# A change to a kernel

A Trainium2 kernel in Tile. Each change is traced through the code before it is run; then its result is given, and at the end why.

## The inputs

From the reference program:

~~~python
D_MODEL = 1024
BATCH = 1
SEQ = 512
DEPTH = 1
CHUNK = 64
Q_BLOCK = 128
NORM_EPS = 1e-5
POOL_WIDTH = D_MODEL // 2
POOL_WINDOWS = (2, 4, 8, 16)
POOL_GROUPS = len(POOL_WINDOWS)
POOL_GROUP_DIM = POOL_WIDTH // POOL_GROUPS
DIFF_HEADS = 4
DIFF_HEAD_DIM = 64
DIFF_V_DIM = 2 * DIFF_HEAD_DIM
DIFF_WIDTH = DIFF_HEADS * DIFF_V_DIM
QK_WIDTH = DIFF_HEADS * 2 * DIFF_HEAD_DIM
MIX_WIDTH = POOL_WIDTH + DIFF_WIDTH
IN_WIDTH = POOL_WIDTH + 2 * QK_WIDTH + DIFF_WIDTH
ROT_DIM = DIFF_HEAD_DIM // 4
ROPE_THETA = 500000.0
MEM_LEN = 256
X_HEADS = 4
X_HEAD_DIM = D_MODEL // X_HEADS
N_EXPERTS = 32
TOP_K = 4
D_EXPERT = D_MODEL
SWIGLU_ALPHA = 1.702
SWIGLU_LIMIT = 7.0
EXPERT_BLOCK = 128
HEAD_DIM = 64
RWKV_HEADS = 12
RWKV_WIDTH = RWKV_HEADS * HEAD_DIM
DECAY_LORA = 64
ICLR_LORA = 64
GATE_LORA = 128
ATTN_GROUPS = ((128, 1), (512, 4), (2048, 16))
HEADS_PER_GROUP = 4
ATTN_HEADS = HEADS_PER_GROUP * len(ATTN_GROUPS)
ATTN_WIDTH = ATTN_HEADS * HEAD_DIM
ATTN_BLOCK = 128
def setup_inputs(seed=0):
    out = dict(first_inputs(seed))
    for name, value in second_inputs(seed + 1).items():
        if name != "x":
            out[name + "_2"] = value
    return out
def setup_inputs(seed=0):
    import zlib
    import numpy as np
    out = dict(_drawn_inputs(seed))
    spreads = {}
    factors = {'lambda_k2': 5.774,
     'xattn_norm_g': 8.0,
     'mem_norm_g': 6.171,
     'b_gu': 32.221,
     'b_down': 35.615,
     'g_post_mix_2': 3.784,
     'w2_2': 8.0,
     'lnx_w_2': 4.282,
     'lnx_b_2': 8.0,
     'g_pre_ffn_2': 2.891,
     'g_post_ffn_2': 3.934,
     'ffn_norm_g': 4.378,
     'b_router': 6.622}
    for name, (base, spread) in spreads.items():
        noise = np.random.default_rng([zlib.crc32(name.encode()), seed]).standard_normal(out[name].shape)
        drawn = base * np.exp(spread * noise) if base else spread * noise
        out[name] = __import__('jax').numpy.asarray(drawn.astype(out[name].dtype))
    for name, factor in factors.items():
        out[name] = (out[name] * factor).astype(out[name].dtype)
    return out
~~~

## The kernel

This version passes the check below. Parts that the changes do not touch are left out, as marked.

~~~python
import math
from contextlib import ExitStack
import ml_dtypes
import numpy as np
import concourse.bass as bass
import concourse.tile as tile
from concourse import mybir
from concourse.masks import make_identity
F32 = mybir.dt.float32
F32R = mybir.dt.float32r
BF16 = mybir.dt.bfloat16
I32 = mybir.dt.int32
# ... lines 13 to 17 left out
DRAM = bass.MemoryType.DRAM
S = 512
D = 1024
NT = 4
KD = 8
M = 256
E = 32
# ... lines 25 to 55 left out
def _consts():
# ... lines 57 to 65 left out
    cnt = np.stack([1.0 / np.minimum(np.arange(1, 17), w).astype(np.float32) for w in (2, 4, 8, 16)])
# ... lines 67 to 174 left out
def run(gen):
    for _ in gen:
        pass
class K:
    def __init__(self, tc, I, out, ctx):
        self.tc, self.nc, self.I, self.out, self.ctx = tc, tc.nc, I, out, ctx
        self.const = ctx.enter_context(tc.tile_pool(name="const", bufs=1))
        self.res = ctx.enter_context(tc.tile_pool(name="res", bufs=1))
        self.vecs = self.const.tile([128, NVEC], F32, name="vecs")
        self.ident = self.const.tile([128, 128], F32, name="ident")
        self.ones = self.const.tile([128, 512], F32, name="ones")
        self.xres = self.res.tile([128, NT, D], F32, name="xres")
        self.psp = ctx.enter_context(tc.tile_pool(name="psp", bufs=8, space=PSUM))
        self.dp = ctx.enter_context(tc.tile_pool(name="dp", bufs=1, space=DRAM))
# ... lines 189 to 191 left out
    def pool(self, c, name, **kw):
        return c.enter_context(self.tc.tile_pool(name=name, bufs=1, reuse_waits="tile", **kw))
# ... lines 194 to 198 left out
    def t(self, name, dt=F32, n=512):
        return self.tp.tile([128, 512], dt, tag="t", name=name, bufs=self.b_t)[:, :n]
    def bank(self):
        return self.psp.tile([128, 512], F32, tag="ps", name="ps")
    def small(self, name, shape, dt=F32, bufs=2):
        return self.mp.tile(shape, dt, tag=name, name=name, bufs=bufs)
    def load_consts(self):
        nc = self.nc
        for tt in range(NT):
# ... lines 208 to 211 left out
        self.mhalf = self.const.tile([128, NT], F32, name="mhalf")
# ... lines 213 to 226 left out
        hi = self.wp.tile([128, self.wide], F32R, tag="whi", name="whi", bufs=self.b_hl)
        lo = self.wp.tile([128, self.wide], F32R, tag="wlo", name="wlo", bufs=self.b_hl)
# ... lines 229 to 231 left out
    def weights(self, aps, n=None, ahead=1):
        q, i = [], 0
        for j in range(len(aps)):
            while i < len(aps) and i <= j + ahead:
                q.append(self.weight(aps[i], n))
                i += 1
            if self.bg is not None:
                self.bg(1.0)
            yield q.pop(0)
    def after(self, f):
        self.later.append(f)
    def run_later(self):
        fs, self.later = self.later, []
        for f in fs:
            f()
    def start(self, gen):
        self.active.append(gen)
        self.advance(gen)
# ... lines 250 to 254 left out
    def step(self):
        for gen in list(self.active):
            self.advance(gen)
    def drain(self):
        while self.active:
            self.step()
# ... lines 261 to 264 left out
        nc.tensor.matmul(ps, ah, bh, start=first, stop=False)
        nc.tensor.matmul(ps, ah, bl, start=False, stop=False)
        nc.tensor.matmul(ps, al, bh, start=False, stop=last)
# ... lines 268 to 270 left out
        for hi, lo in self.weights(wchunks, n, ahead):
# ... lines 272 to 282 left out
    def gemm_N(self, wchunks, x, ntt, evac, n=512, kk=2, tail=1, ahead=1):
        nc = self.nc
        pss = [self.bank() for _ in range(ntt)]
        nch = len(wchunks)
        held = []
        def part(c, hi, lo, tt):
            ts = slice(tt * 128, tt * 128 + 128)
# ... lines 290 to 294 left out
        for c, (hi, lo) in enumerate(self.weights(wchunks, kk * n, ahead)):
# ... lines 296 to 302 left out
        for tt in range(ntt):
# ... lines 304 to 309 left out
    def split(self, hi, lo, src, scale=None):
# ... lines 311 to 317 left out
    def square(self, ss, i, x):
        junk = self.small("junk", [128, 512], BF16, 1)
        self.nc.scalar.activation(out=junk, in_=x, func=AF.Square, accum_out=ss[:, i:i + 1])
    def sums(self):
        return self.small("ss", [128, 2], F32, 8)
# ... lines 323 to 329 left out
    def norm(self, xs, tt, eps, ev, ss=None):
        if ss is None:
            ss = self.sums()
# ... lines 333 to 337 left out
    def scale(self, r):
        dg = self.t("dg", n=128)
        self.nc.vector.tensor_scalar_mul(out=dg, in0=self.ident, scalar1=r)
        return dg
    def turn(self, terms, tt, ev):
        pss = []
        for kq in range(2):
            ps = self.bank()
            for k in range(4):
                c = slice(k * 128, k * 128 + 128)
                for i, (xs, dg) in enumerate(terms):
                    self.nc.tensor.matmul(ps[:, c], xs[kq][:, c], dg, start=i == 0, stop=i == len(terms) - 1)
            pss.append(ps)
        yield
        yield from ev(tt, pss)
    def halves(self, pool, nt, tag="h"):
        hi = [pool.tile([128, 4, nt * 128], F32R, tag=tag, name="hh", bufs=4) for _ in range(2)]
        lo = [pool.tile([128, 4, nt * 128], F32R, tag=tag, name="hl", bufs=4) for _ in range(2)]
        return hi, lo, (lambda k: hi[k // 4][:, k % 4, :], lambda k: lo[k // 4][:, k % 4, :])
    def evac_norm(self, hi, lo, a, b=None):
        nc = self.nc
        def f(tt, pss):
            ts = slice(tt * 128, tt * 128 + 128)
# ... lines 361 to 373 left out
    def x_half(self, tt, hf):
        return self.xres[:, tt, hf * 512:(hf + 1) * 512]
    def x_halves(self, tt):
        return [self.x_half(tt, hf) for hf in range(2)]
    def add_res(self, tt, ps, c0, n=512):
        x = self.xres[:, tt, c0:c0 + n]
        self.nc.vector.tensor_tensor(out=x, in0=x, in1=ps, op=ALU.add)
    def phase1(self):
        nc, tc, I = self.nc, self.tc, self.I
# ... lines 383 to 388 left out
        hi, lo, h = self.halves(hp, NT)
        ev = self.evac_norm(hi, lo, self.vec("attn_norm_g", 0, 8))
        for tt in range(NT):
            self.start(self.norm(self.x_halves(tt), tt, 1e-5, ev))
            self.step()
        self.drain()
        memt = []
        for tt in range(2):
# ... lines 397 to 401 left out
        def pool_evac(g, ps):
# ... lines 403 to 421 left out
            def product():
                ps2 = self.bank()
                nc.tensor.matmul(ps2, wpool[:, g * 128:(g + 1) * 128], mx, start=True, stop=True)
                mixh[g], mixl[g] = self.t("mixh", F32R), self.t("mixl", F32R)
                self.split(mixh[g], mixl[g], ps2, self.vec("pool_scale", g))
# ... lines 427 to 458 left out
        for tt in range(2):
            ss = self.sums()
# ... lines 461 to 469 left out
        at = lambda name, n=512: ap.tile([128, 512], F32, tag="at", name=name, bufs=16)[:, :n]
# ... lines 471 to 483 left out
        ev = self.evac_norm(mhi, mlo, self.vec("mem_norm_g", 0, 8))
        for tt in range(2):
            self.start(self.turn([(memn[tt], self.ident)], tt, ev))
        self.drain()
# ... lines 488 to 513 left out
        def scores(hh, qb):
            n = (qb + 1) * 128
            es, rs = [], []
# ... lines 517 to 546 left out
        def values(hh, aT):
            po = self.bank()
            ss = p.tile([128, NT], F32, tag="dss", name="dss", bufs=2)
# ... lines 550 to 572 left out
        ss = [self.sums() for _ in range(NT)]
        def first(tt, ps):
# ... lines 575 to 597 left out
        hi, lo, h = self.halves(hp, NT)
        ev = self.evac_norm(hi, lo, self.vec("xattn_norm_g", 0, 8))
        def last(tt, ps):
# ... lines 601 to 604 left out
        self.drain()
# ... lines 606 to 630 left out
    def phase2(self, cx, ox, c3, h):
        nc, I = self.nc, self.I
# ... lines 633 to 696 left out
        run(self.gemm_N([I["w_co"][1, c] for c in range(4)], o, NT, lambda tt, ps: self.start(self.route(tt, ps)), tail=3))
        self.drain()
        cx.close()
        self.route_end()
    def route_begin(self):
        nc, I = self.nc, self.I
        self.r = r = {}
        self.cx = ExitStack()
        xp = self.pool(self.cx, "xg", side="right")
        self.xg = [xp.tile([128, D], F32, name=f"xg{j}") for j in range(3)]
# ... lines 707 to 710 left out
        self.cr = ExitStack()
# ... lines 712 to 716 left out
        nc.vector.tensor_tensor(out=wr, in0=wr, in1=self.vec("ffn_norm_g", 0, 8).unsqueeze(2).to_broadcast([128, 8, E]), op=ALU.mult)
        r["wr"] = wr
        r["br"] = p.tile([128, E], F32, name="br")
        nc.scalar.dma_start(out=r["br"], in_=I["b_router"][0].partition_broadcast(128))
        r["bd"] = p.tile([32, D], F32, name="bd")
        nc.scalar.dma_start(out=r["bd"], in_=I["b_down"])
        r["gb"] = [self.t("gb") for _ in range(2)]
        for hf in range(2):
            nc.scalar.dma_start(out=r["gb"][hf], in_=I["rows"][0, hf * 512:(hf + 1) * 512].partition_broadcast(128))
# ... lines 726 to 728 left out
        r["list"] = None
        self.h3d = self.dp.tile([S, D], F32, name="h3d")
        self.gov = self.const.tile([128, NT, E], F32, name="gov")
        self.cmax_i = self.const.tile([128, 1], I32, name="cmax_i")
        self.tok_i = self.const.tile([128, E], I32, name="tok_i")
        self.tok_f = self.const.tile([128, E], F32, name="tok_f")
        self.gate = self.const.tile([128, E], F32, name="gate")
    def route(self, tt, ps):
        nc, tc = self.nc, self.tc
        p, r = self.rp, self.r
        self.add_res(tt, ps, 512)
        x = self.xres[:, tt, :]
        ss = self.sums()
        for hf in range(2):
            self.square(ss, hf, self.x_half(tt, hf))
        rs = self.rstd(ss, 1e-5)
        yield
        xT = [self.t("rxT") for _ in range(2)]
        for kq in range(2):
            ps = self.bank()
            for k in range(4):
                c = (kq * 4 + k) * 128
                nc.tensor.transpose(ps[:, k * 128:(k + 1) * 128], x[:, c:c + 128], self.ident)
            if kq:
                nc.scalar.copy(xT[kq], ps)
            else:
                nc.vector.tensor_copy(xT[kq], ps)
        yield
        pl = self.bank()[:, :E]
        for k in range(KD):
            nc.tensor.matmul(pl, xT[k // 4][:, (k % 4) * 128:(k % 4) * 128 + 128], r["wr"][:, k, :], start=k == 0, stop=k == KD - 1)
        for hf in range(2):
            h3 = self.t("h3")
            nc.vector.scalar_tensor_tensor(out=h3, in0=self.x_half(tt, hf), scalar=rs, in1=r["gb"][hf],
                                           op0=ALU.mult, op1=ALU.mult)
            nc.sync.dma_start(out=self.h3d[tt * 128:(tt + 1) * 128, hf * 512:(hf + 1) * 512], in_=h3)
        yield
        lg = p.tile([128, E], F32, tag="lg", name="lg", bufs=2)
        nc.vector.scalar_tensor_tensor(out=lg, in0=pl, scalar=rs, in1=r["br"], op0=ALU.mult, op1=ALU.add)
# ... lines 768 to 774 left out
        oneh = V[:, :, 2, :]
        nc.vector.tensor_tensor(out=oneh, in0=self.iota[:, :E].unsqueeze(1).to_broadcast([128, 4, E]),
                                in1=ef.unsqueeze(2).to_broadcast([128, 4, E]), op=ALU.is_equal)
        nc.vector.tensor_reduce(out=mask, in_=oneh.rearrange("p k e -> p e k"), axis=AX.X, op=ALU.add)
# ... lines 779 to 782 left out
        nc.scalar.activation(out=gt, in_=top[:, 0:4], func=AF.Exp, bias=gs, accum_out=gsum)
# ... lines 784 to 786 left out
        for t2 in range(tt):
            nc.tensor.matmul(pr, self.ones[:, 0:128], r["mask"][:, t2], start=False, stop=t2 == tt - 1)
        nc.vector.reciprocal(out=gsum, in_=gsum)
        nc.vector.tensor_scalar_mul(out=gt, in0=gt, scalar1=gsum)
        nc.vector.tensor_scalar_mul(out=V[:, :, 0, :], in0=oneh, scalar1=r["tokid"][:, tt:tt + 1])
        nc.vector.tensor_tensor(out=V[:, :, 1, :], in0=oneh, in1=gt.unsqueeze(2).to_broadcast([128, 4, E]), op=ALU.mult)
        yield
        tmk = p.tile([128, 4, E], F32, tag="tmk", name="tmk", bufs=2)
        nc.vector.tensor_tensor(out=tmk, in0=oneh, in1=pr.unsqueeze(1).to_broadcast([128, 4, E]), op=ALU.mult)
        nc.vector.tensor_reduce(out=rk, in_=tmk, axis=AX.X, op=ALU.add)
        sl = self.t("slots")
        nc.vector.tensor_tensor(out=sl.rearrange("p (k s) -> p k s", k=4), in0=self.iota[:, :128].unsqueeze(1).to_broadcast([128, 4, 128]),
                                in1=rk.unsqueeze(2).to_broadcast([128, 4, 128]), op=ALU.is_equal)
        yield
        if r["list"] is None:
            r["list"] = self.bank()
        pl = r["list"][:, :3 * E]
# ... lines 804 to 806 left out
    def route_end(self):
# ... lines 808 to 810 left out
        pl = r["list"]
# ... lines 812 to 817 left out
        self.gather(0)
        self.gather(1)
    def gather(self, e):
        self.nc.gpsimd.indirect_dma_start(
            out=self.xg[e % 3], out_offset=None, in_=self.h3d[:, :],
            in_offset=bass.IndirectOffsetOnAxis(ap=self.tok_i[:, e:e + 1], axis=0),
            bounds_check=S - 1, oob_is_err=False)
    def route_rest(self):
# ... lines 826 to 828 left out
        for tt in range(NT):
            nc.tensor.matmul(pc, self.ones[:, 0:128], r["mask"][:, tt], start=tt == 0, stop=tt == NT - 1)
        cmax = p.tile([128, 1], F32, name="cmax")
        nc.vector.tensor_reduce(out=cmax, in_=pc, axis=AX.X, op=ALU.max)
        nc.vector.tensor_copy(self.cmax_i, cmax)
# ... lines 834 to 837 left out
        for tt in range(NT):
            nc.vector.tensor_reduce(out=gd[:, tt], in_=G[:, tt].rearrange("p k e -> p e k"), axis=AX.X, op=ALU.add)
        pt = self.bank()
        for tt in range(NT):
            nc.tensor.transpose(pt[0:E, tt * 128:(tt + 1) * 128], gd[:, tt], self.ident)
        gT = self.t("gT")[0:E]
        nc.scalar.copy(gT, pt[0:E])
        for tt in range(NT):
            nc.vector.tensor_tensor(out=G[:, tt], in0=G[:, tt], in1=ovm[:, tt].unsqueeze(2).to_broadcast([128, 4, E]), op=ALU.mult)
            nc.vector.tensor_reduce(out=self.gov[:, tt], in_=G[:, tt].rearrange("p k e -> p e k"), axis=AX.X, op=ALU.add)
        for tt in range(NT):
            for hf in range(2):
                ps = self.bank()
                nc.tensor.matmul(ps, gT[:, tt * 128:(tt + 1) * 128], r["bd"][:, hf * 512:hf * 512 + 512], start=True, stop=True)
                self.add_res(tt, ps, hf * 512)
        self.cr.close()
    def ada(self):
        nc, I = self.nc, self.I
        p = self.mp
        c2 = p.tile([128, KD], F32, name="c2")
        nc.scalar.dma_start(out=c2, in_=I["c2"])
        cs = p.tile([128, KD], F32, name="cs")
        nc.scalar.activation(out=cs, in_=c2, func=AF.Silu)
        self.mod = self.const.tile([128, 48], F32, name="mod")
        self.gg = [[self.const.tile([128, 512], F32, name=f"gg{a}{b}") for b in range(2)] for a in range(2)]
        return self.ada_steps(cs)
    def ada_steps(self, cs):
        nc, I = self.nc, self.I
        p = self.mp
        for cc in range(6):
            acc = p.tile([128, 1024], F32, tag="acc", name="acc", bufs=1)
            for k in range(KD):
# ... lines 870 to 873 left out
                else:
                    nc.scalar.mul(raw, raw, cs[:, k:k + 1])
# ... lines 876 to 878 left out
            for j in range(8):
                nc.tensor.matmul(ps[:, j:j + 1], acc[:, j * 128:(j + 1) * 128], self.ones[:, 0:1], start=True, stop=True)
            nc.vector.tensor_tensor(out=self.mod[:, cc * 8:(cc + 1) * 8], in0=ps[:, 0:8], in1=self.vec("b_ada_2", cc * 8, 8), op=ALU.add)
            if cc % 3 == 2:
                a = cc // 3
                for hf in range(2):
                    br = self.t("brow")[0:1]
                    c0 = cc * 1024 + hf * 512
                    nc.scalar.dma_start(out=br, in_=I["b_ada"][:, c0:c0 + 512])
                    ps = self.bank()
                    nc.tensor.matmul(ps, self.ones[:, 0:128], acc[:, hf * 512:hf * 512 + 512], start=True, stop=False)
                    nc.tensor.matmul(ps, self.ones[0:1, 0:128], br, start=False, stop=True)
                    gp = self.t("gp")
                    nc.scalar.dma_start(out=gp, in_=I["rows"][2 + a, hf * 512:(hf + 1) * 512].partition_broadcast(128))
                    nc.vector.tensor_tensor(out=self.gg[a][hf], in0=ps, in1=gp, op=ALU.mult)
            yield 1.0
    def stage_a(self):
        with ExitStack() as c:
            self.pools(c, "A", 28, 4, 3)
            self.bg = Fill(self.ada())
            self.phase2(*self.phase1())
# ... lines 900 to 964 stand in the diff
        for c in range(4):
            cs = slice(c * 512, c * 512 + 512)
            raw = self.t("braw")
            for r0 in (0, 32):
                nc.scalar.dma_start(out=raw[r0:r0 + 32], in_=I["b_gu"][:, cs])
            nc.scalar.copy(bhl[:, cs], raw[0:64])
            nc.gpsimd.tensor_tensor(out=bhl[32:64, cs], in0=raw[32:64], in1=bhl[32:64, cs], op=ALU.subtract)
        sel = xp.tile([64, E], F32R, name="bsel")
        nc.vector.tensor_tensor(out=sel[0:32], in0=self.ident[0:32, 0:32], in1=self.ident[0:32, 32:64], op=ALU.add)
        nc.vector.tensor_tensor(out=sel[32:64], in0=self.ident[32:64, 32:64], in1=self.ident[32:64, 0:32], op=ALU.add)
        self.bhl, self.bsel = bhl, sel
    def bias_mm(self, ps, e, c0):
        self.nc.tensor.matmul(ps, self.bsel[:, e:e + 1].to_broadcast([64, 128]), self.bhl[:, c0:c0 + 512],
                              start=False, stop=True)
    def phase4(self):
        nc, tc, I = self.nc, self.tc, self.I
        p = self.mp
        def xT(e):
            x = self.xg[e % 3]
            hi = [self.t("xTh", F32R) for _ in range(2)]
            lo = [self.t("xTl", F32R) for _ in range(2)]
            for b in range(2):
                ps = self.bank()
                for k in range(4):
# ... lines 989 to 996 stand in the diff
                    kk = 2 * c + k
                    xs = slice((kk % 4) * 128, (kk % 4) * 128 + 128)
                    a = (x[0][kk // 4][:, xs], x[1][kk // 4][:, xs])
                    for g, ps in enumerate(pss):
                        nc.tensor.matmul(ps, a[0], hi[:, k, g], start=kk == 0, stop=False)
                        nc.tensor.matmul(ps, a[0], lo[:, k, g], start=False, stop=False)
# ... lines 1003 to 1011 stand in the diff
            nc.vector.tensor_scalar_min(out=g_, in0=pss[0], scalar1=7.0)
            nc.vector.tensor_scalar(out=u_, in0=pss[1], scalar1=7.0, scalar2=-7.0, op0=ALU.min, op1=ALU.max)
            nc.scalar.activation(out=g_, in_=g_, func=AF.Silu, scale=1.702)
            nc.vector.scalar_tensor_tensor(out=h, in0=u_, scalar=1.0, in1=g_, op0=ALU.add, op1=ALU.mult)
            return h
        def hT(h):
            hi, lo = self.t("hTh", F32R), self.t("hTl", F32R)
            ps = self.bank()
            for k in range(4):
# ... lines 1021 to 1029 stand in the diff
            for g in range(2):
                hi, lo = self.t("yh", F32R), self.t("yl", F32R)
                gate = self.gate[:, e:e + 1]
                if e == E - 1:
                    self.split(hi, lo, py[g], gate)
                else:
                    y = self.t("y")
                    nc.scalar.activation(out=y, in_=py[g], func=AF.Copy, scale=gate)
                    nc.scalar.copy(hi, y)
# ... lines 1039 to 1091 stand in the diff
        nc.vector.scalar_tensor_tensor(out=a, in0=self.mod[:, scale * 8:scale * 8 + 8], scalar=1.0, in1=self.vec(gname, 0, 8),
# ... lines 1093 to 1131 stand in the diff
        DP = self.dp
        t4 = lambda name: sp.tile([128, 1024], F32, tag="t4", name=name, bufs=self.b_t4)
        self.dAM = DP.tile([8, 128, 12, 64], F32, name="dAM")
        self.dMR = DP.tile([8, 128, 12, 64], F32, name="dMR")
        self.dBK = DP.tile([8, 128, 6, 128], F32, name="dBK")
        self.dV = DP.tile([8, 128, 6, 128], F32, name="dV")
        self.dR = DP.tile([8, 128, 6, 64], F32, name="dR")
        self.dN = DP.tile([12, 8, 64, 64], F32, name="dN")
        self.dG = DP.tile([6, 128, 512], F32, name="dG")
        self.dBV = DP.tile([6, 128, 512], F32, name="dBV")
        strict, incl = self.cst(sp, "strict"), self.cst(sp, "incl")
# ... lines 1143 to 1163 left out
        def shift_evac(j, ps):
            f = order[j]
            t = self.t("sh")
            nc.scalar.activation(out=t, in_=ps, func=AF.Copy, scale=omu[:, f:f + 1])
# ... lines 1168 to 1170 left out
        gemm = Fill(self.gemm_T([I["w_sh"][j] for j in range(20)], h, KD, S, shift_evac))
# ... lines 1172 to 1176 left out
        def take(f):
            used.append(f)
            return P.pop(f)
# ... lines 1180 to 1183 left out
        nc.scalar.activation(out=pg, in_=pg, func=AF.Tanh, scale=0.5)
        nc.vector.tensor_scalar(out=pg, in0=pg, scalar1=0.5, scalar2=0.5, op0=ALU.mult, op1=ALU.add)
        W = {}
        def lora(q):
            fs = slice(q * 128, q * 128 + 128)
            ps = self.bank()
            nc.tensor.matmul(ps, wa2[0:64, fs], wa[0:64], start=True, stop=True)
            w = self.t("w")
            nc.scalar.activation(out=w, in_=ps, func=AF.Tanh, bias=hw0[:, q:q + 1], scale=0.5)
            ps = self.bank()
            nc.tensor.matmul(ps, wa2[64:128, fs], wa[64:128], start=True, stop=True)
            a = self.t("a")
            nc.scalar.activation(out=a, in_=ps, func=AF.Tanh, bias=ha0[:, q:q + 1], scale=0.5)
            ps = self.bank()
            nc.tensor.matmul(ps, g2[:, fs], pg, start=True, stop=True)
            gt = self.t("gt")
            nc.scalar.copy(gt, ps)
            nc.sync.dma_start(out=self.dG[q], in_=gt)
            nc.vector.tensor_scalar(out=a, in0=a, scalar1=0.5, scalar2=0.5, op0=ALU.mult, op1=ALU.add)
            nc.scalar.activation(out=w, in_=w, func=AF.Exp, scale=cdec, bias=bdec)
# ... lines 1204 to 1209 left out
            nc.vector.tensor_copy(self.PC[:, q, :].unsqueeze(2), P3[:, :, 63:64])
# ... lines 1211 to 1227 left out
        def operands(q, kk):
            a, Pc, iP = W.pop(q)
# ... lines 1230 to 1243 left out
            for h2 in range(2):
                r = slice(64 * h2, 64 * h2 + 64)
# ... lines 1246 to 1264 left out
        def tokens(q, src, dst):
            nat = t4("nat")
            for b in range(2):
                ps = self.bank()
                for c in range(4):
                    cc = (b * 4 + c) * 128
                    nc.tensor.transpose(ps[:, c * 128:(c + 1) * 128], src[:, cc:cc + 128], self.ident)
                nc.scalar.copy(nat[:, b * 512:(b + 1) * 512], ps)
            nc.sync.dma_start(out=dst[:, :, q, :].rearrange("c p t -> p c t"), in_=nat.rearrange("p (c t) -> p c t", c=8))
        def products(q, AR, BK):
# ... lines 1275 to 1279 left out
            for h2 in range(2):
                own = slice(64 * h2, 64 * h2 + 64)
                oth = slice(64 - 64 * h2, 128 - 64 * h2)
                nc.gpsimd.tensor_copy(AM4[own, :, h2], AR4[own, :, 0, :])
                for b in range(2):
# ... lines 1285 to 1290 left out
                    cs = slice(b * 4, b * 4 + 4)
                    bc = lambda m, r: m[r].unsqueeze(1).to_broadcast([m[r].shape[0], 4, 64])
                    nc.vector.tensor_tensor(out=MR4[:, cs, h2], in0=p4[:, :, 1, :], in1=bc(incl, slice(0, 128)), op=ALU.mult)
                    nc.vector.tensor_tensor(out=AM4[oth, cs, h2], in0=p4[oth, :, 0, :], in1=bc(strict, oth), op=ALU.mult)
                    nc.vector.tensor_tensor(out=NT3[own, cs], in0=p4[own, :, 0, :], in1=bc(strict, own), op=ALU.mult)
            for h2 in range(2):
                own = slice(64 * h2, 64 * h2 + 64)
                nc.sync.dma_start(out=self.dN[2 * q + h2].rearrange("c s t -> s c t"), in_=NT3[own])
            for src, dst in ((MR4, self.dMR), (AM4, self.dAM)):
                nc.sync.dma_start(out=dst[:, :, 2 * q:2 * q + 2, :].rearrange("c p h t -> p c h t"), in_=src)
        lora(0)
        prev = None
        for q in range(7):
# ... lines 1304 to 1306 left out
            if prev is not None:
# ... lines 1308 to 1313 left out
            if prev is not None:
# ... lines 1315 to 1324 left out
    def rwkv_inverse(self, sp):
        nc = self.nc
        DP = self.dp
# ... lines 1328 to 1332 left out
        for b in range(2):
# ... lines 1334 to 1337 left out
            for t in range(1, 32):
                prv = pr[:, :t * t].rearrange("p (s u) -> p s u", s=t)
                nc.vector.tensor_tensor(out=prv, in0=U[:, 0:t, 0:t],
                                        in1=Nt[:, 0:t, t].unsqueeze(1).to_broadcast([96, t, t]), op=ALU.mult)
# ... lines 1342 to 1392 left out
    def rwkv_chain(self, sp):
# ... lines 1394 to 1397 left out
        ch = lambda name: sp.tile([128, 768], F32, tag="ch", name=name, bufs=8)
# ... lines 1399 to 1412 left out
        for c in range(8):
# ... lines 1414 to 1446 left out
            half, cc = c // 4, c % 4
# ... lines 1448 to 1453 left out
    def rwkv_out(self, half):
        nc = self.nc
        hs = slice(half * 256, half * 256 + 256)
# ... lines 1457 to 1469 left out
        ps = self.bank()
        for d in range(3):
            nc.tensor.matmul(ps[0:6], self.ind[:, 6 * d:6 * d + 6], ld[d][2], start=d == 0, stop=d == 2)
        rs = self.t("ors")[0:6]
# ... lines 1474 to 1487 left out
        nc, I = self.nc, self.I
# ... lines 1489 to 1508 left out
        nc, I = self.nc, self.I
# ... lines 1510 to 1518 left out
    def attn(self, sp, ap):
# ... lines 1520 to 1562 left out
        def values(j, pT):
# ... lines 1564 to 1568 left out
            for g in range(2):
                hd = 4 * (g + 1) + j
# ... lines 1571 to 1582 left out
        def step(j, b):
            if s2:
                jb, *a = s2.pop()
                pe.setdefault(jb, []).append(weigh(*a))
            if s1:
                jb, *a = s1.pop()
                s2.append((jb, *exps(*a)))
            if b < 4 and j < 4:
                s1.append((j, *scores(j, b)))
# ... lines 1592 to 1613 left out
    def post_norm(self, tt, y0, ps, gg, ss, out=None):
# ... lines 1615 to 1620 left out
        for hf, y in enumerate((y0, y1)):
# ... lines 1622 to 1626 left out
    def stage_p(self):
        nc, tc, I = self.nc, self.tc, self.I
# ... lines 1629 to 1632 left out
        ch = ExitStack()
        hp = self.pool(ch, "hP", side="right")
        hi, lo, h = self.halves(hp, NT)
# ... lines 1636 to 1693 left out
        with ExitStack() as c2:
# ... lines 1695 to 1699 left out
            for q in range(6):
                for half in range(2):
                    hs = slice(half * 256, half * 256 + 256)
# ... lines 1703 to 1714 left out
            ys, ss = {}, [self.sums() for _ in range(NT)]
            m = (lambda k: mh[k], lambda k: ml[k])
            def first(tt, ps):
# ... lines 1718 to 1723 left out
            ev = self.evac_norm(hi, lo, a, b)
            def last(tt, ps):
# ... lines 1726 to 1728 left out
            self.drain()
        c.close()
        return cf, h
    def stage_f(self, cf, h):
        nc, I = self.nc, self.I
        with ExitStack() as c:
# ... lines 1735 to 1746 left out
            ys, ss = {}, [self.sums() for _ in range(NT)]
# ... lines 1748 to 1756 left out
            for j in range(2):
                parts.clear()
                def last(tt, ps, j=j):
# ... lines 1760 to 1764 left out
            self.drain()
# ... lines 1766 to 1776 left out
    arrays, I = {}, {}
# ... lines 1778 to 1780 left out
        I[name] = nc.dram_tensor("in_" + name, a.shape, mybir.dt.from_np(a.dtype), kind="ExternalInput").ap()
# ... lines 1782 to 1786 left out
~~~

## The check

Each version is built for the chip and then run in the instruction-level simulator with its race detector on. The run must end, and the outputs must be finite and agree with the reference within bounds. A version can fail by a data race, a semaphore race, a deadlock, NaN or inf, wrong values, a read of memory that it has not written, or a refusal by the build. The simulator fills memory that was never written with NaN and refuses most reads of bytes that still belong to an earlier tile. Tile gives a tile its slot at its first write; tiles of one tag take their slots in the order in which the code first writes them, while other ready work may be reordered; a deadlock over slots is found when the kernel is built.

## Change 1, to the kernel above

~~~diff
--- before.py
+++ after.py
@@ -900,65 +900,64 @@
             self.bg.flush()
             self.bg = None
             self.route_rest()
-    def overflow(self):
+    def overflow(self, cnt):
         nc, tc, I = self.nc, self.tc, self.I
-        cnt = nc.values_load(self.cmax_i[0:1, 0:1], min_val=0, max_val=S)
+        xd = self.dp.tile([KD, 128, S], F32, name="ovx")
+        hd = self.dp.tile([KD, 128, S], F32, name="ovh")
         with tc.If(cnt > 128):
-            with ExitStack() as c:
-                p = c.enter_context(tc.tile_pool(name="ov", bufs=1))
-                xT = p.tile([128, KD, S], F32, name="ovx")
+            for tt in range(NT):
+                for b in range(2):
+                    x, xT = self.t("ovr"), self.t("ovt")
+                    nc.sync.dma_start(out=x, in_=self.h3d[tt * 128:(tt + 1) * 128, b * 512:b * 512 + 512])
+                    ps = self.bank()
+                    for k in range(4):
+                        nc.tensor.transpose(ps[:, k * 128:(k + 1) * 128], x[:, k * 128:(k + 1) * 128], self.ident)
+                    nc.scalar.copy(xT, ps)
+                    nc.sync.dma_start(out=xd[b * 4:b * 4 + 4, :, tt * 128:(tt + 1) * 128].rearrange("k p t -> p k t"),
+                                      in_=xT.rearrange("p (k t) -> p k t", k=4))
+            with tc.For_i(0, E, 1) as e:
+                g = self.small("ovg", [128, NT], F32, 1)
+                nc.vector.tensor_copy(g.unsqueeze(2), self.gov[:, :, bass.ds(e, 1)])
+                def product(src, x, bias=None):
+                    pss = [[self.bank() for _ in range(2)] for _ in range(NT)]
+                    for k in range(KD):
+                        xk = self.t("ovk")
+                        nc.sync.dma_start(out=xk, in_=x[k])
+                        for j in range(2):
+                            w = self.t("ovw")
+                            c = (k % 2) * 1024 + j * 512
+                            nc.sync.dma_start(out=w, in_=src(k // 2)[:, c:c + 512])
+                            for tt in range(NT):
+                                nc.tensor.matmul(pss[tt][j], xk[:, tt * 128:(tt + 1) * 128], w, start=k == 0,
+                                                 stop=bias is None and k == KD - 1)
+                    for j in range(2 if bias is not None else 0):
+                        br = self.t("ovb")[0:1]
+                        nc.sync.dma_start(out=br, in_=I["b_gu"][bass.ds(e, 1), bias + j * 512:bias + j * 512 + 512])
+                        for tt in range(NT):
+                            nc.tensor.matmul(pss[tt][j], self.ones[0:1, 0:128], br, start=False, stop=True)
+                    return pss
+                for half in range(2):
+                    pss = product(lambda c: I["w_gu"][bass.ds(e, 1), half, c].squeeze(0), xd, half * 1024)
+                    hs = []
+                    for tt in range(NT):
+                        a, u, hb = self.t("ova"), self.t("ovu"), self.t("ovhb")
+                        nc.vector.tensor_scalar_min(out=a, in0=pss[tt][0], scalar1=7.0)
+                        nc.vector.tensor_scalar(out=u, in0=pss[tt][1], scalar1=7.0, scalar2=-7.0, op0=ALU.min, op1=ALU.max)
+                        nc.scalar.activation(out=a, in_=a, func=AF.Silu, scale=1.702)
+                        nc.vector.scalar_tensor_tensor(out=hb, in0=u, scalar=1.0, in1=a, op0=ALU.add, op1=ALU.mult)
+                        hs.append(hb)
+                    for k in range(4):
+                        ps = self.bank()
+                        for tt in range(NT):
+                            nc.tensor.transpose(ps[:, tt * 128:(tt + 1) * 128], hs[tt][:, k * 128:(k + 1) * 128], self.ident)
+                        hT = self.t("ovhT")
+                        nc.scalar.mul(hT, ps, 1.0 / 1.702)
+                        nc.sync.dma_start(out=hd[half * 4 + k], in_=hT)
+                pss = product(lambda c: I["w_down"][bass.ds(e, 1), c].squeeze(0), hd)
                 for tt in range(NT):
-                    xr = p.tile([128, D], F32, tag="ovr", name="ovr", bufs=1)
-                    nc.sync.dma_start(out=xr, in_=self.h3d[tt * 128:(tt + 1) * 128, :])
-                    for b in range(2):
-                        ps = self.bank()
-                        for k in range(4):
-                            nc.tensor.transpose(ps[:, k * 128:(k + 1) * 128], xr[:, (b * 4 + k) * 128:(b * 4 + k + 1) * 128], self.ident)
-                        nc.scalar.copy(xT[:, b * 4:b * 4 + 4, tt * 128:(tt + 1) * 128], ps.rearrange("p (k t) -> p k t", k=4))
-                with tc.For_i(0, E, 1) as e:
-                    hT = p.tile([128, KD, S], F32, name="ovh")
-                    g = p.tile([128, NT], F32, name="ovg")
-                    nc.vector.tensor_copy(g.unsqueeze(2), self.gov[:, :, bass.ds(e, 1)])
-                    br = p.tile([1, 2 * D], F32, name="ovb")
-                    nc.sync.dma_start(out=br, in_=I["b_gu"][bass.ds(e, 1), :])
-                    def product(src, nch, x, c0=None):
-                        pss = [[self.bank() for _ in range(2)] for _ in range(NT)]
-                        for ch in range(nch):
-                            w = p.tile([128, 2048], F32, tag="ovw", name="ovw", bufs=2)
-                            nc.sync.dma_start(out=w, in_=src(ch))
-                            w4 = w.rearrange("p (k g c) -> p k g c", k=2, g=2)
-                            for k in range(2):
-                                for tt in range(NT):
-                                    for j in range(2):
-                                        nc.tensor.matmul(pss[tt][j], x[:, 2 * ch + k, tt * 128:(tt + 1) * 128], w4[:, k, j],
-                                                         start=ch == 0 and k == 0, stop=c0 is None and ch == nch - 1 and k == 1)
-                        for tt in range(NT if c0 is not None else 0):
-                            for j in range(2):
-                                nc.tensor.matmul(pss[tt][j], self.ones[0:1, 0:128], br[:, c0 + j * 512:c0 + j * 512 + 512],
-                                                 start=False, stop=True)
-                        return pss
-                    for half in range(2):
-                        pss = product(lambda ch: I["w_gu"][bass.ds(e, 1), half, ch].squeeze(0), 4, xT, half * 1024)
-                        hs = []
-                        for tt in range(NT):
-                            a = p.tile([128, 512], F32, tag="ova", name="ova", bufs=2)
-                            u = p.tile([128, 512], F32, tag="ovu", name="ovu", bufs=2)
-                            nc.vector.tensor_scalar_min(out=a, in0=pss[tt][0], scalar1=7.0)
-                            nc.vector.tensor_scalar(out=u, in0=pss[tt][1], scalar1=7.0, scalar2=-7.0, op0=ALU.min, op1=ALU.max)
-                            nc.scalar.activation(out=a, in_=a, func=AF.Silu, scale=1.702)
-                            hb = p.tile([128, 512], F32, tag="ovhb", name="ovhb", bufs=4)
-                            nc.vector.scalar_tensor_tensor(out=hb, in0=u, scalar=1.0, in1=a, op0=ALU.add, op1=ALU.mult)
-                            hs.append(hb)
-                        for k in range(4):
-                            ps = self.bank()
-                            for tt in range(NT):
-                                nc.tensor.transpose(ps[:, tt * 128:(tt + 1) * 128], hs[tt][:, k * 128:(k + 1) * 128], self.ident)
-                            nc.scalar.mul(hT[:, half * 4 + k, :], ps, 1.0 / 1.702)
-                    pss = product(lambda ch: I["w_down"][bass.ds(e, 1), ch].squeeze(0), 4, hT)
-                    for tt in range(NT):
-                        for j in range(2):
-                            x = self.x_half(tt, j)
-                            nc.vector.scalar_tensor_tensor(out=x, in0=pss[tt][j], scalar=g[:, tt:tt + 1], in1=x, op0=ALU.mult, op1=ALU.add)
+                    for j in range(2):
+                        x = self.x_half(tt, j)
+                        nc.vector.scalar_tensor_tensor(out=x, in0=pss[tt][j], scalar=g[:, tt:tt + 1], in1=x, op0=ALU.mult, op1=ALU.add)
     def moe_bias(self, xp):
         nc, I = self.nc, self.I
         bhl = xp.tile([64, 2 * D], F32R, name="bhl")
@@ -989,8 +988,8 @@
                     nc.tensor.transpose(ps[:, k * 128:(k + 1) * 128], x[:, (b * 4 + k) * 128:(b * 4 + k + 1) * 128], self.ident)
                 self.split(hi[b], lo[b], ps)
             return hi, lo
-        def product(pss, chunks, x, last=False):
-            for c, (hi, lo) in enumerate(self.weights(chunks)):
+        def product(pss, weights, x, last=False):
+            for c, (hi, lo) in enumerate(weights):
                 hi = hi.rearrange("p (k g c) -> p k g c", k=2, g=2)
                 lo = lo.rearrange("p (k g c) -> p k g c", k=2, g=2)
                 for k in range(2):
@@ -1003,9 +1002,11 @@
                     for g, ps in enumerate(pss):
                         nc.tensor.matmul(ps, a[1], hi[:, k, g], start=False, stop=last and kk == 7)
                 self.step()
+                if c == 1:
+                    self.run_later()
         def gu(e, x, half):
             pss = [self.bank(), self.bank()]
-            product(pss, [I["w_gu"][e, half, c] for c in range(4)], x)
+            product(pss, self.weights([I["w_gu"][e, half, c] for c in range(4)]), x)
             for g, ps in enumerate(pss):
                 self.bias_mm(ps, e, half * 1024 + g * 512)
             g_, u_, h = self.t("g_"), self.t("u_"), self.t("hb")
@@ -1021,9 +1022,10 @@
                 nc.tensor.transpose(ps[:, k * 128:(k + 1) * 128], h[:, k * 128:(k + 1) * 128], self.ident)
             self.split(hi, lo, ps, 1.0 / 1.702)
             return hi, lo
-        def down(e, hts):
+        def down(e, hts, w=None):
             py = [self.bank(), self.bank()]
-            product(py, [I["w_down"][e, c] for c in range(4)], list(zip(*hts)), True)
+            w = w or self.weights([I["w_down"][e, c] for c in range(4)])
+            product(py, w, list(zip(*hts)), True)
             oneh = self.t("oneh", F32R)
             nc.vector.tensor_scalar(out=oneh, in0=self.iota, scalar1=self.tok_f[:, e:e + 1], scalar2=None, op0=ALU.is_equal)
             ys = []
@@ -1039,53 +1041,78 @@
                     nc.gpsimd.tensor_tensor(out=lo, in0=y, in1=hi, op=ALU.subtract)
                 ys.append((hi, lo))
             return oneh, ys
-        def spread(rows, last=False):
+        def to_tokens(ps, rows, tt, g, start=True):
+            for i, (oneh, ys) in enumerate(rows):
+                for k in range(2):
+                    nc.tensor.matmul(ps, oneh[:, tt * 128:tt * 128 + 128], ys[g][k], start=start and i == 0 and k == 0,
+                                     stop=i == len(rows) - 1 and k == 1)
+        def spread(rows):
             yield
             for tt in range(NT):
-                ts = slice(tt * 128, tt * 128 + 128)
                 for g in range(2):
-                    ps = self.bank()
-                    for i, (oneh, ys) in enumerate(rows):
-                        for k in range(2):
-                            nc.tensor.matmul(ps, oneh[:, ts], ys[g][k], start=i == 0 and k == 0,
-                                             stop=i == len(rows) - 1 and k == 1)
-                    if last:
-                        self.add_res(tt, ps, g * 512)
-                    else:
-                        t = self.t("yt")
-                        nc.scalar.copy(t, ps)
-                        x = self.x_half(tt, g)
-                        nc.gpsimd.tensor_tensor(out=x, in0=x, in1=t, op=ALU.add)
+                    ps, t = self.bank(), self.t("yt")
+                    to_tokens(ps, rows, tt, g)
+                    nc.scalar.copy(t, ps)
+                    x = self.x_half(tt, g)
+                    nc.gpsimd.tensor_tensor(out=x, in0=x, in1=t, op=ALU.add)
                     yield
+        def last_rows(rows):
+            gb = [self.t("fgb") for _ in range(2)]
+            for g in range(2):
+                nc.scalar.dma_start(out=gb[g], in_=I["rows"][1, g * 512:g * 512 + 512].partition_broadcast(128))
+            yield
+            for tt in range(NT):
+                ss = self.fs[:, 4 * tt:4 * tt + 4]
+                for g in range(2):
+                    ps, x = self.bank(), self.x_half(tt, g)
+                    nc.tensor.matmul(ps, self.ident, x, start=True, stop=False)
+                    to_tokens(ps, rows, tt, g, False)
+                    self.square(ss, g, ps)
+                    nc.vector.tensor_tensor(out=x, in0=ps, in1=gb[g], op=ALU.mult)
+                for g in range(2):
+                    self.square(ss, 2 + g, self.x_half(tt, g))
+            yield
+        self.fs = self.const.tile([128, 4 * NT], F32, name="fs")
+        cnt = None
         xs = {0: xT(0)}
         h0, rows = {}, []
-        for e in range(E + 1):
-            if e < E:
-                hA = gu(e, xs[e], 0)
+        for e in range(E):
+            hA = gu(e, xs[e], 0)
+            if e == 0:
+                cnt = nc.values_load(self.cmax_i[0:1, 0:1], min_val=0, max_val=S)
             if e > 0:
                 ht = [hT(t) for t in h0.pop(e - 1)]
-            if e < E:
-                hB = gu(e, xs.pop(e), 1)
-                h0[e] = (hA, hB)
-                if e + 2 < E:
-                    self.gather(e + 2)
-                if e + 1 < E:
-                    xs[e + 1] = xT(e + 1)
+            hB = gu(e, xs.pop(e), 1)
+            h0[e] = (hA, hB)
+            if e + 2 < E:
+                self.gather(e + 2)
+            if e + 1 < E:
+                xs[e + 1] = xT(e + 1)
             if e > 0:
+                if e == E - 1:
+                    last = []
+                    self.after(lambda: last.extend(hT(t) for t in h0.pop(e)))
                 rows.append(down(e - 1, ht))
-                if len(rows) == 2 or e == E:
-                    self.start(spread(rows, e == E))
+                if len(rows) == 2 or e == E - 1:
+                    self.start(spread(rows))
                     rows = []
-            if e == E - 1 and rows:
-                self.start(spread(rows))
-                rows = []
+        w = self.weights([I["w_down"][E - 1, c] for c in range(4)], ahead=2)
+        first = next(w)
+        self.drain()
+        import concourse.tile as T_; print("FREE", T_.free_sbuf_bytes_per_partition(tc))
+        self.overflow(cnt)
+        def again():
+            yield first
+            yield from w
+        g = last_rows(rows)
+        self.start(g)
+        rows.append(down(E - 1, last, again()))
         self.drain()
     def stage_m(self):
         with ExitStack() as c:
             self.pools(c, "M", 24, 4, 3, 2048)
             self.phase4()
         self.cx.close()
-        self.overflow()
     def mod_cols(self, gname, shift, scale):
         nc = self.nc
         a = self.small("modA", [128, KD], F32, 2)
@@ -1093,39 +1120,25 @@
                                        op0=ALU.add, op1=ALU.mult)
         return a, self.mod[:, shift * 8:shift * 8 + 8]
     def combine(self, ev):
-        nc, I = self.nc, self.I
-        with ExitStack() as c:
-            cp = self.pool(c, "comb")
-            gb = cp.tile([128, D], F32, name="fgb")
-            nc.scalar.dma_start(out=gb, in_=I["rows"][1, :].partition_broadcast(128))
-            def chain(tt):
-                x = self.x_halves(tt)
-                ss = [self.sums() for _ in range(2)]
-                for hf in range(2):
-                    self.square(ss[0], hf, x[hf])
-                    nc.vector.tensor_tensor(out=x[hf], in0=x[hf], in1=gb[:, hf * 512:hf * 512 + 512], op=ALU.mult)
-                yield
-                for hf in range(2):
-                    self.square(ss[1], hf, x[hf])
-                m = cp.tile([128, 2], F32, tag="m", name="m", bufs=NT)
-                r = cp.tile([128, 2], F32, tag="r", name="r", bufs=NT)
-                for i in range(2):
-                    nc.gpsimd.tensor_scalar(out=m[:, i:i + 1], in0=ss[i][:, 0:1], scalar1=ss[i][:, 1:2], scalar2=1.0 / D,
-                                            op0=ALU.add, op1=ALU.mult)
-                nc.gpsimd.tensor_scalar_add(out=m[:, 0:1], in0=m[:, 0:1], scalar1=1e-5)
-                nc.gpsimd.tensor_scalar(out=m[:, 1:2], in0=m[:, 0:1], scalar1=1e-6, scalar2=m[:, 1:2], op0=ALU.mult, op1=ALU.add)
-                nc.gpsimd.tensor_tensor(out=r[:, 1:2], in0=m[:, 1:2], in1=self.mhalf[:, 0:1], op=ALU.pow)
-                rs.append((m, r))
-                yield
-                yield from self.turn([(x, self.scale(r[:, 1:2]))], tt, ev)
-            rs = []
-            for tt in range(NT):
-                self.start(chain(tt))
-                self.step()
-            self.drain()
-            for tt, (m, r) in enumerate(rs):
-                nc.gpsimd.tensor_tensor(out=r[:, 0:1], in0=m[:, 0:1], in1=self.mhalf[:, 0:1], op=ALU.pow)
-                nc.gpsimd.tensor_scalar_mul(out=self.xres[:, tt, :], in0=self.xres[:, tt, :], scalar1=r[:, 0:1])
+        nc = self.nc
+        s = self.fs.rearrange("p (t i h) -> p t i h", t=NT, i=2)
+        m = self.small("fm", [128, NT, 2], F32, 1)
+        r = self.small("fr", [128, NT, 2], F32, 1)
+        def chain(tt):
+            for i in range(2):
+                nc.gpsimd.tensor_scalar(out=m[:, tt, i:i + 1], in0=s[:, tt, i, 0:1], scalar1=s[:, tt, i, 1:2], scalar2=1.0 / D,
+                                        op0=ALU.add, op1=ALU.mult)
+            nc.gpsimd.tensor_scalar_add(out=m[:, tt, 0:1], in0=m[:, tt, 0:1], scalar1=1e-5)
+            nc.gpsimd.tensor_scalar(out=m[:, tt, 1:2], in0=m[:, tt, 0:1], scalar1=1e-6, scalar2=m[:, tt, 1:2], op0=ALU.mult, op1=ALU.add)
+            nc.gpsimd.tensor_tensor(out=r[:, tt, 1:2], in0=m[:, tt, 1:2], in1=self.mhalf[:, 0:1], op=ALU.pow)
+            yield
+            yield from self.turn([(self.x_halves(tt), self.scale(r[:, tt, 1:2]))], tt, ev)
+        for tt in range(NT):
+            self.start(chain(tt))
+        self.drain()
+        nc.gpsimd.tensor_tensor(out=r[:, :, 0], in0=m[:, :, 0], in1=self.mhalf, op=ALU.pow)
+        for tt in range(NT):
+            nc.gpsimd.tensor_scalar_mul(out=self.xres[:, tt, :], in0=self.xres[:, tt, :], scalar1=r[:, tt, 0:1])
     def rwkv_prep(self, h, sp, fill):
         nc, tc, I = self.nc, self.tc, self.I
         p = self.mp
~~~

### Trace

1. The hunks in order.
 - `overflow` takes `cnt`. It stages x and h in DRAM tiles `xd`, `hd` ([8,128,512]) and uses tag `t`, banks and the small tile `ovg`.
 - phase4 `product` takes a weight generator and calls `run_later` at c == 1.
 - `down` takes an optional `w`.
 - `spread` is split into `to_tokens`, `spread` and `last_rows`. The last writes `self.fs` [128,16] and xres.
 - The loop runs e = 0..31, with `values_load` at e == 0 and `hT` of expert 31 deferred through `after`. Overflow now precedes the last `down`, behind a debug print.
 - `stage_m` drops its overflow call. `combine` reads `self.fs` and uses small tiles `fm`, `fr`.

2. Overflow's x staging. Each trip writes `ovr` from h3d columns `b*512`, transposes four 128-blocks into one bank, copies to `xT`, and stores to `xd[b*4:b*4+4, :, tt*128...]`. For b = 1, tt = 3 that is k = 4..7, tokens 384..511. Eight trips cover all of `xd`. `x[k]` is then [128,512], as `ovk` is. DMA reads DRAM and SBUF only, and PSUM leaves through ScalarE, so the operands are legal.

3. Overflow's loop. Does `product` name the right weight columns? Before, chunk ch was viewed as (k g c) with 2*2*512. Now `c = (k % 2)*1024 + j*512` of `src(k // 2)`: k = 7, j = 1 gives chunk 3, columns 1536..2047, the same element. The bias is `bias + j*512` for half*1024. `hd[half*4+k]` covers 0..7 before the down product reads it. The same DRAM tiles carry those dependencies.

4. Banks and slots there. `pss` takes 4*2 = 8 banks, all of them, after `self.drain()` left no generator holding one. The two activations of each tt read their banks before the transposes ask for one. Tag `t` holds 4 tiles of `last`, up to 4 of `hs` and a few temporaries against 24 slots. No cycle appears.

5. Deferred `hT`. The lambda reads `e` late; `down(30)` runs it at c == 1 while e is still 31, so `h0.pop(31)` finds (hA, hB) set just above. `last` receives two (hi, lo) pairs before `down(31)` reads them. `zip(*hts)` then gives the hi pair and the lo pair, as `x[0][kk // 4]` and `x[1][kk // 4]` need. That is sound.

6. Weights of the final `down`. `next(w)` with ahead=2 issues chunks 0, 1, 2. `again()` yields `first`, then the rest; chunk 3 is issued only after the c = 0 matmuls were written. Three hi and three lo tiles are live at most, so even three slots each suffice. The count is four chunks, and `kk == 7` falls in c = 3.

7. Pairing of rows. `down(0)` enters at e = 1, `down(1)` at e = 2, and a spread starts. Downs 0..30 number 31, so at e = 31 one entry remains and is started by `e == E - 1`. Then `rows = []` binds a new list, empty. Only expert 31 is owed.

8. Does `last_rows` see expert 31? The lines are `g = last_rows(rows)`, `self.start(g)`, `rows.append(down(E - 1, last, again()))`. `start` is printed: it appends to `active` and calls `advance`. The body of `advance` is left out; its use by `start`, `step` and `drain` is to resume a generator. This first resume allocates `gb`, issues its DMAs and stops at the first `yield`.

9. Python then evaluates `down(E - 1, ...)` before `rows.append`. Inside, `product` runs c = 0: its matmuls, then `self.step()`, which advances every active generator. `g` resumes past its first `yield` with `rows` still of length 0. `to_tokens` loops over `enumerate(rows)` with no trip, so it writes no matmul for any tt = 0..3, g = 0..1.

10. What is computed instead. For tt = 0, g = 0: `matmul(ps, self.ident, x, start=True, stop=False)` puts x alone in the bank. `square` sums x squared, and the Vector line writes `x = ps * gb`. So do tt = 1, 2 and 3. The generator reaches its second `yield`. At c = 1 `step` resumes it to its end. By c = 3 it is gone, `down` returns (oneh, ys), the append reaches a list nobody reads again, and the final `drain` has nothing for it.

11. Does the missing stop change the data? The Trainium skill's PSUM page states that `last_mm` has no observable effect and that a synchronised read mid-group is allowed. The bank thus holds x, finite. Whether the simulator objects to an unclosed group is not printed.

12. Could another line add expert 31? `route_rest` adds only the `b_down` product. `overflow` adds assignments past 128 through `gov`. `combine` only scales xres. None adds the ordinary output of expert 31. Every token with 31 in its top four and a slot under 128 lacks that gated term, both in the residual and in the norm sums, and stage P inherits it.

13. `self.fs`. Indices 4*tt + g and 4*tt + 2 + g fill all 16 columns, and `p (t i h)` with i=2 reads raw sums at i = 0 and scaled ones at i = 1. `mhalf` is [128,4], matching `r[:, :, 0]`. GpSimd touches SBUF only. Four `turn` calls take 2 banks each, 8 in all, each drained by `ev`, so no shortage is shown. Everything read in `combine` has a writer.

14. `values_load` at e == 0 reads `cmax_i`, written in `route_rest` in stage A. The print calls `T_.free_sbuf_bytes_per_partition(tc)`, whose definition is not printed; nothing can be rested on it.

15. Weighing. The emission order in steps 8 to 10 is fixed by Python, independent of the scheduler, so the loss of expert 31 occurs on every schedule. The values stay finite and ordered. An unknown refusal over the print or the open group is only possible. The forecast is finite wrong values, from 8 by 4 matmuls that are never written.

Verdict before the run: it gives wrong values (chance of passing: 5 in 100).

### Result

The version deadlocked.

~~~text
DeadlockException: Deadlock detected!
Tile whi_14924 (needed by I-14926, InstTensorCopy from kernel.py::229) is waiting for a slot of tag 'whi' (without tag= or offset=, a tile's tag is its name) of pool 'wpM' (bufs=3); all of that tag's slots are held by whi_14175, whi_14181, whi_14187.
Tile ovr_14242 (needed by I-14241, BassTileConditionalBlock from kernel.py::907) is waiting for a slot of tag 't' of pool 'tpM' (bufs=24); only 4 of that tag's slots are held (by hTh_14111, hTh_14120, hTl_14112, hTl_14121), but this control-flow block can't start until as many are free as its body uses.
If the tiles on a line above must be live at the same time, raise bufs= for their tag or give some of them another tag.
  line 1796, in kernel: with tile.TileContext(nc) as tc:
~~~

## Trying a fix

Tag `t` of `tpM` has 24 slots. The four held, `hTh_14111`, `hTh_14120`, `hTl_14112` and `hTl_14121`, are `last`, written inside `down(30)` and read by `down(31)` after `overflow`. The If block wants more than the 20 free; its body writes far more than 24 tiles, so likely all 24. It never starts, so `down(31)` never frees `last` or the three `whi` tiles from `next(w)`, and chunk 3's `whi_14924` waits behind them. The change set this off by putting overflow between those writes and reads, on tag `t`. Nothing in `t` may live across it: expert 31's `h` can sit in `xg[1]`, already transposed, and `hT` can follow. Deferring `hT` alone would still hold two `hb`. Step 9's early resume of `last_rows` needs mending too.

~~~diff
--- before.py
+++ after.py
@@ -1010,5 +1010,6 @@
             for g, ps in enumerate(pss):
                 self.bias_mm(ps, e, half * 1024 + g * 512)
-            g_, u_, h = self.t("g_"), self.t("u_"), self.t("hb")
+            g_, u_ = self.t("g_"), self.t("u_")
+            h = self.t("hb") if e < E - 1 else self.xg[e % 3][:, half * 512:half * 512 + 512]
             nc.vector.tensor_scalar_min(out=g_, in0=pss[0], scalar1=7.0)
             nc.vector.tensor_scalar(out=u_, in0=pss[1], scalar1=7.0, scalar2=-7.0, op0=ALU.min, op1=ALU.max)
@@ -1090,7 +1091,4 @@
                 xs[e + 1] = xT(e + 1)
             if e > 0:
-                if e == E - 1:
-                    last = []
-                    self.after(lambda: last.extend(hT(t) for t in h0.pop(e)))
                 rows.append(down(e - 1, ht))
                 if len(rows) == 2 or e == E - 1:
@@ -1102,10 +1100,12 @@
         import concourse.tile as T_; print("FREE", T_.free_sbuf_bytes_per_partition(tc))
         self.overflow(cnt)
+        last = [hT(t) for t in h0.pop(E - 1)]
         def again():
             yield first
             yield from w
         g = last_rows(rows)
+        next(g)
+        rows.append(down(E - 1, last, again()))
         self.start(g)
-        rows.append(down(E - 1, last, again()))
         self.drain()
     def stage_m(self):
~~~

After the drain no `t` tile has a later reader, so all 24 slots can be free for the block. `xg[1]` takes both halves of 512 columns, with no gather left to overwrite them, and costs no space. `next(g)` fetches `gb`; the append precedes the resume, so eight groups gain expert 31's two matmuls each. Risks are a need inside the body for more than 24 slots or 8 banks, and untested code in `combine`. Chance of passing: 77 in 100.

The patched version passed the check.

The run confirms that the patched version builds and agrees with the reference; it was not run on a chip. The patch cures the fault by emptying `t` before the block. It gives up the transposes of expert 31 inside `down(30)`. A pool of overflow's own, as before the change, could be another place to mend; whether SBUF has room for it beside stage M's pools is not shown. The move of `self.start(g)` was not run alone, so its need rests on the code and on `advance`, whose body is left out.

## Why change 1 failed

The deciding rule comes from the message: the block "can't start until as many are free as its body uses". The body makes 16 tiles of `t` in the staging, 42 per half and 24 in the last product, 124 in all; the demand is likely capped at the tag's slots. Before the change, overflow had its own `ov` pool and was called after stage M's pools had closed.

On a chip. The build stops while the instructions are being ordered, so no program exists and nothing reaches a chip.

The trace in hindsight. Step 4 went wrong: "Tag `t` holds 4 tiles of `last`, up to 4 of `hs` and a few temporaries against 24 slots. No cycle appears." It counted tiles live at one moment and assumed that the block could start with some slots taken. It never compared the body's whole demand with the slots free at entry, nor asked who frees the held ones. It also named two activations as the readers of each tt's banks, where `tensor_scalar_min` and `tensor_scalar` on VectorE read them; that slip changes nothing. `self.pools(c, "M", 24, 4, 3, 2048)`, the `self.t` calls under `tc.If`, and `down(E - 1, last, ...)` after it were all printed.

Step 6 counted the `whi` slots correctly, but did not notice that the matmuls freeing them lie beyond the block. Step 15 allowed only the print or the open group as a refusal. Its "8 by 4 matmuls" is also a miscount: for expert 31 `to_tokens` writes two in each of the eight groups, so 16 would be missing.

Steps 8 to 10 describe a second fault, which no run showed, because the build stopped first. The patched version does not have it: `next(g)` leaves `g` out of `active` while `down` runs, and `self.start(g)` resumes it only after the append.

To carry over. When a control-flow block stands between a tile's write and its last read, compare the slots its body needs of each shared tag with those free at entry. Where too few are free, the slots still missing must not be freed only by code that has to wait until after the block. A held slot of a tag that the body does not use does no harm: the patched version still holds three `whi` tiles across the block.
